# A change to a kernel

A Trainium2 kernel in raw Bass. Each change is traced through the code before it is run; then its result is given, and at the end why.

## The inputs

From the reference program:

~~~python
D_MODEL = 1024
BATCH = 1
SEQ = 1024
DEPTH = 2
DEC_BATCH = 8
DEC_SEQ = 8
PAST_LEN = 512
PAGE_SIZE = 128
N_A_LAYERS = DEPTH // 2
N_B_LAYERS = DEPTH - N_A_LAYERS
D_RNN = (D_MODEL * 5) // 4
RG_BLOCKS = 16
RG_BLOCK_W = D_RNN // RG_BLOCKS
RG_CONV_W = 4
RG_C = 8.0
N_HEADS = 16
HEAD_DIM = 64
Q_BLOCK = 128
D_FF = 3 * D_MODEL
FFN_CONV_W = 3
EPS = 1e-6
kernel_name = 'yoco_rglru_fox_convffn_step'
~~~

The reference program's inputs, by name, type and shape:

~~~text
x_prompt: float32 [1, 1024, 1024]
x_sample: float32 [8, 8, 1024]
c_prompt: float32 [1, 1024]
c_sample: float32 [8, 1024]
cache_k: float32 [40, 128, 16, 64]
cache_v: float32 [40, 128, 16, 64]
cache_logf: float32 [40, 128, 16]
page_table: int32 [8, 4]
state_rglru_conv: float32 [1, 8, 3, 1280]
state_rglru_h: float32 [1, 8, 1280]
state_ffn_conv: float32 [2, 8, 2, 6144]
mod_w: float32 [2, 1024, 6144]
mod_b: float32 [2, 6144]
norm_mix_g: float32 [2, 1024]
norm_ffn_g: float32 [2, 1024]
rg_w_in: float32 [1, 1024, 2560]
rg_conv_w: float32 [1, 4, 1280]
rg_conv_b: float32 [1, 1280]
rg_wa: float32 [1, 16, 80, 80]
rg_ba: float32 [1, 1280]
rg_wx: float32 [1, 16, 80, 80]
rg_bx: float32 [1, 1280]
rg_lambda: float32 [1, 1280]
rg_w_out: float32 [1, 1280, 1024]
kv_norm_g: float32 [1024]
kv_mod_w: float32 [1024, 2048]
kv_mod_b: float32 [2048]
kv_w: float32 [1024, 2064]
kv_b_f: float32 [16]
fa_wq: float32 [1, 1024, 1024]
fa_wo: float32 [1, 1024, 1024]
ffn_w_up: float32 [2, 1024, 6144]
ffn_conv_w: float32 [2, 3, 6144]
ffn_conv_b: float32 [2, 6144]
ffn_w_down: float32 [2, 3072, 1024]
final_norm_g: float32 [1024]
~~~

## The kernel

This version passes the check below. Parts that the changes do not touch are left out, as marked.

~~~python
from contextlib import ExitStack, contextmanager
import concourse.bass as bass
from concourse import mybir
ALU = mybir.AluOpType
ACT = mybir.ActivationFunctionType
F32 = mybir.dt.float32
F32R = mybir.dt.float32r
BF16 = mybir.dt.bfloat16
AX_X = mybir.AxisListType.X
P = 128
D = 1024
KT = D // P
SEQ = 1024
NB, TD = 8, 8
TS = NB * TD
PAD = 2
S0 = SEQ + PAD
T = S0 + TS
PC = S0 // 3
TC = SEQ + TS
# ... lines 21 to 25 left out
FT = D_FF // P
GC = 4
# ... lines 28 to 31 left out
EPS = 1e-6
# ... lines 33 to 56 left out
NORMS = [(mod_at(0, SH1), mod_at(0, SC1)), (mod_at(0, SH2), mod_at(0, SC2)), (KV_SH, KV_SC),
         (mod_at(1, SH1), mod_at(1, SC1)), (mod_at(1, SH2), mod_at(1, SC2)), None]
# ... lines 59 to 76 left out
XW = 4
# ... lines 78 to 87 left out
        done = min(MOD_SLICES, done + (4 if kind == "r" else BURST))
    return done
# ... lines 90 to 95 stand in the diff
    return min(QUARTER * j, T - QUARTER)
U_RG, U_OUT, U_FFN, U_LF, U_D = 2 * RT, 2 * KT, 2 * FT + NG * GC, 2, KT
UNITS_1 = U_RG + U_OUT + U_FFN + U_LF + 3 * U_D
UNITS_2 = U_D + U_FFN
# ... lines 100 to 105 stand in the diff
    def next(self, k=1):
        self.n += k
        return self.n + self.loop
    def now(self):
        return self.n + self.loop
@contextmanager
def rounds(eng, trips, per):
    before = [(c, c.n, c.loop) for c in per]
    with eng.Fori(0, trips) as i:
        for c, k in per.items():
            c.loop = c.loop + i * k
        yield i
    for c, n, loop in before:
        assert c.n - n == per[c], (c.sem, c.n - n, per[c])
        c.n, c.loop = n + per[c] * trips, loop
def trunk(nc, I, O):
# ... lines 122 to 124 left out
    def at(name, off, shape, dt=F32):
        size = 4 if dt != BF16 else 2
        for s in shape[1:]:
            size *= s
        placed.append(off + size)
        assert off + size <= 212832, (name, off + size)
        return nc.alloc_sbuf_tensor_at(name, shape, dt, offset=B0 + off, align_bytes=4)
# ... lines 132 to 139 left out
    TB = T * 4
    O_X, O_HN, O_R3, O_W, O_C = 0, KT * TB, 3 * KT * TB, 3 * KT * TB + 65408, 3 * KT * TB + 65408 + 6 * UNIT * 4
# ... lines 142 to 147 stand in the diff
    WL = w("WL", [P, 2, UNIT], F32R)
    c = Area(O_C, 212832)
    MOD = c("MOD", [P, MT, NV])
    MODB = c("MODB", [P, MT])
    NGAIN = c("NGAIN", [P, 6, KT])
    RS_OFF = c.off
    RS = c("RS", [P, T])
    ID = c("ID", [P, P])
    ONES = c("ONES", [P, P])
    IDB = c("IDB", [P, P], BF16)
    MSKB = c("MSKB", [P, P], BF16)
    RGP = c("RGP", [P, RT, 8])
    SP4 = c("SP4", [P, RT])
    SPT = c("SPT", [P, 4, RT])
    H0 = c("H0", [P, RT, NB])
    KVB = c("KVB", [NH, 1])
    CT = c("CT", [P, KT, NV])
    SG = c("SG", [P, KT, NV])
# ... lines 166 to 171 stand in the diff
    CQ_OFF = c.off
    CQ = c("CQ", [P, KT, NH])
    HST = at("HST", CQ_OFF, [P, RT, NV])
    EA = c("EA", [P, P])
    BM = c("BM", [P, NB])
    MQ = c("MQ", [P, TD])
# ... lines 178 to 182 left out
    CUM_OFF = c.off
    CUM = c("CUM", [NH, SEQ])
    TNS = at("TNS", CUM_OFF, [P, KT, TS])
    CUMM = at("CUMM", CUM_OFF, [P, PAST + TS])
    CUMS = at("CUMS", RS_OFF, [P, PAST + TS])
    MKS = at("MKS", RS_OFF + 4 * (PAST + TS), [P, NB, TS])
    n_ = Area(O_R3, O_W)
    TN = n_("TN", [P, 2, T])
    n_.off = O_R3 + 2 * TB
    SV = n_("SV", [P, 4, QUARTER])
    assert n_.off <= O_R3 + 16384
    n_.off = O_R3 + 2 * GC * TB
    SQ = n_("SQ", [P, 2, T])
    ACC = n_("ACC", [P, T])
    MU = [at(f"MU{n}", O_R3 + (16384 + 4096 * n if n < 4 else 48000 + 4096 * (n - 4)), [P, 2, 512]) for n in range(8)]
    CTP = at("CTP", CUM_OFF + 2048, [P, KT, 32])
# ... lines 199 to 227 left out
    WF = 2 + S0 + NB * (2 + TD)
    FU = f("FU", [P, 2, WF])
    FC = f("FC", [P, 2, T])
    FHALO = f("FHALO", [P, 2 * FT, NB * 2])
    FST = f("FST", [P, 2 * FT, 2 * NV])
    FCW = f("FCW", [P, 2 * FT, 4])
# ... lines 234 to 246 left out
    TQ = kv("TQ", [P, 2, T])
# ... lines 248 to 274 left out
    VB = [a(f"VB{n}", [P, NPG, D]) for n in range(2)]
    OS = a("OS", [P, 2 * P])
# ... lines 277 to 279 left out
    EAK = [w2(f"EAK{e}", [P, P]) for e in range(2)]
    EAP = w2("EAP", [P, P])
    KN = w2("KN", [P, KT, TS])
    VST = w2("VST", [P, KT, TS])
# ... lines 284 to 287 left out
    VN = b("VN", [TS, D])
    SS = [b(f"SS{e}", [P, KEYS]) for e in range(2)]
    PTS = at("PTS", CUM_OFF, [P, NPG + 1, P])
    LFP = CUMM[:, 0:PAST]
    OH = at("OH", O_HN, [P, KT, T], F32R)
    OL = at("OL", O_R3, [P, KT, T], F32R)
    KSC = nc.dram_tensor("k_split", [NH, 2, HD, SEQ], F32, kind="Internal").ap()
# ... lines 295 to 297 left out
    NCS = nc.dram_tensor("logs", [NH, 2, SEQ], F32, kind="Internal").ap()
# ... lines 299 to 306 stand in the diff
        const_rows kq_in0 kq_in1 kq_in2 kq_in3 x_kept x_again v_in0 v_in1 s_ready max_done exp_done inv_done p_normed turned0 turned1 pt_act pt_dve weighed
# ... lines 308 to 310 left out
    S = {n: ctx.enter_context(nc.semaphore(n)) for n in names}
# ... lines 312 to 317 left out
    def req(ap):
        return ap.rearrange("p (b t) -> p b t", b=NB)
    def three(ap):
        return ap.rearrange("p (b x) -> p b x", b=3)
    def prompt(slot, rows=P):
        return three(PS[0:rows, SLOT[slot]:SLOT[slot] + 1536])[:, :, 0:PC]
    def sample(slot, rows=P):
        o = SLOT[slot] + 1024 + SEQ - 2 * PC
        return PS[0:rows, o:o + TS]
    def two(ap):
        return ap.rearrange("p (b x) -> p b x", b=2)
    def two_banks(slot):
# ... lines 330 to 335 stand in the diff
        def weights(first, units, peel, left_out=0):
            k = 0
            if peel:
                for u in range(2):
                    sp.dma_start(WRAW[:, u, :], I["wstream"][u]).then_inc(S[f"w_raw{u}"], 16)
                k = 1
            with sp.Fori(k, units // 2) as i:
# ... lines 343 to 351 stand in the diff
        def first_slice(x):
            if x > 7:
                sp.wait_ge(S["mods_used"], x - 7)
# ... lines 355 to 430 left out
        def keys(k):
            for g, page in enumerate(pages[k]):
                sp.dma_start(KB[k % 3][:, g, :, :], I["cache_k"][page]).then_inc(S[f"kb_in{k % 3}"], 16)
# ... lines 434 to 472 left out
    def _(pool):
# ... lines 474 to 477 left out
        raw, hi = [Count(S["w_raw0"]), Count(S["w_raw1"])], Count(S["pool_hi"])
# ... lines 479 to 495 left out
        def attention():
            for g in range(GROUPS):
                for a, qt in enumerate(TILE_QT[g % 2]):
                    for e in range(2):
# ... lines 500 to 502 left out
                        L = (qt + 1) * P
# ... lines 504 to 520 left out
    def _(pe):
        split = Count(S["split_done"])
        free = [Count(S["free0"]), Count(S["free1"])]
        ready = [S["ready0"], S["ready1"]]
        acc, hn, hh = Count(S["dve_acc"], 2), Count(S["dve_lo"], 1), Count(S["act_hi"])
# ... lines 526 to 531 stand in the diff
            for n, k in enumerate(kts):
                if fresh:
                    pe.wait_ge(fresh.sem, fresh.next())
# ... lines 535 to 541 left out
        def unit_job(u, xh, xl, fresh=None):
            pe.wait_ge(split.sem, split.next())
            pe.wait_ge(free[u].sem, free[u].next())
            job(u, tiles(WH, u), tiles(WL, u), xh, xl, range(KT), fresh=fresh).then_inc(ready[u], 1)
        def two_units(roots_in_psum=True, between=None):
# ... lines 547 to 576 left out
            for k, units in [(k, (0, 1)) for k in range(2, SHARED)] + [(k, (u,)) for u in range(2) for k in range(SHARED, KT)]:
# ... lines 578 to 583 left out
                if units[0] == 0:
                    pe.wait_ge(hn.sem, hn.next())
                for u in units:
# ... lines 587 to 592 stand in the diff
                unit_job(1, xh, xl)
                pairs -= 1
            with rounds(pe, pairs, {split: 2, free[0]: 1, free[1]: 1}):
                for u in range(2):
                    unit_job(u, xh, xl)
        def sums():
# ... lines 599 to 604 left out
            for u in range(2):
                pe.wait_ge(sq.sem, sq.next(1 if u else KT - 1))
                for j in range(4):
                    mm = pe.matmul(PS[32 * j:32 * j + 32, 0:QUARTER], ONES[:, 0:32],
                                   SQ[:, u, quarter(j):quarter(j) + QUARTER], start=False, stop=True, skip_group_check=True)
            mm.then_inc(ready[0], 1)
        def spread():
            pe.wait_ge(rows_done.sem, rows_done.next())
# ... lines 613 to 618 stand in the diff
        def mod_product(x, buf, sem, landed):
# ... lines 620 to 623 left out
                pe.wait_ge(S["mods_tile"], c - 1)
# ... lines 625 to 682 left out
        def out_pair(fresh=None):
            for u in range(2):
                for s in range(2):
                    if u == 0:
                        pe.wait_ge(free[s].sem, free[s].next())
                    pe.wait_ge(split.sem, split.next())
                    job(s, tiles(WH, s), tiles(WL, s), YH, YL, range(RH * u, RH * u + RH), u == 0, u == 1,
                        fresh if s == 0 else None).then_inc(ready[s] if u else S["used_pe"], 1)
# ... lines 691 to 699 stand in the diff
                    pe.wait_ge(act_chunk.sem, chunks)
                    for u in range(2):
                        pe.wait_ge(split.sem, split.next())
# ... lines 703 to 707 left out
            def last_down():
                chunks = act_chunk.next(GC)
                for v in range(4):
# ... lines 711 to 714 left out
                    for part in (range(GC - 1), range(GC - 1, GC)):
                        for s in range(2):
# ... lines 717 to 720 left out
                            at_ = (s * GC + part[0]) * P
                            mm = job(s, lambda n: WH[:, u, at_ + n * P:at_ + (n + 1) * P],
                                     lambda n: WL[:, u, at_ + n * P:at_ + (n + 1) * P], AH, AL, part,
# ... lines 724 to 741 stand in the diff
            for x in (HH, HL):
                for j in range(4):
                    mm = pe.matmul(PS[32 * j:32 * j + NH, 0:LOGQ], LFW[:, k, :],
# ... lines 745 to 751 stand in the diff
            v_kept.next()
            if not first:
                pe.wait_ge(v_kept.sem, v_kept.now())
# ... lines 755 to 759 left out
        turn_values(0, first=True)
# ... lines 761 to 765 left out
        two_units(roots_in_psum=False, between=lambda: turn_values(1))
# ... lines 767 to 898 left out
        turn_back(NB - 1)
# ... lines 900 to 907 stand in the diff
        ready, free = [Count(S["ready0"]), Count(S["ready1"])], [S["free0"], S["free1"]]
        sq_free, x_done, var, tn = Count(S["dve_acc"]), Count(S["x_done"]), Count(S["dve_var"]), Count(S["dve_tn"])
        spread = Count(S["rs_psum"])
        me = Count(S["act_self"])
# ... lines 912 to 915 left out
        def chain(ins):
            ins.then_inc(me.sem, 1)
            act.wait_ge(me.sem, me.next())
        def got(s):
            act.wait_ge(ready[s].sem, ready[s].next())
            act.sem_inc(S["used_act"], 1)
        def squares(made=None):
            with rounds(act, KT // 2, {sq_free: 2} | ({made: 2} if made else {})) as i:
                for u in range(2):
                    if made:
# ... lines 926 to 933 stand in the diff
        def kept(j):
            act.wait_ge(spread.sem, spread.next())
            a, b = QUARTER * j, min(QUARTER * j + QUARTER, T)
# ... lines 937 to 939 left out
        def high(n, tiles=range(KT)):
            for k in tiles:
                sh = NORMS[n][0] + k
                if k == 0 and n != 3:
                    kept(0)
                    for j in range(4):
                        if j < 3:
                            kept(j + 1)
                        act.wait_ge(tn.sem, tn.next())
                        a, b = QUARTER * j, min(QUARTER * j + QUARTER, SEQ)
                        ins = act.activation(HH[:, 0, a:b], TN[:, 0, a:b], ACT.Identity, bias=MOD[:, sh, 0:1])
                        if j in (1, 2):
                            ins.then_inc(S["hi_part"], 1)
                else:
                    act.wait_ge(tn.sem, tn.next())
                    ins = act.activation(HH[:, k, 0:SEQ], (TQ if n == 3 else TN)[:, k % 2, 0:SEQ], ACT.Identity,
                                         bias=MOD[:, sh, 0:1])
                ins.then_inc(S["act_hi"], 1)
                if k == 1:
                    act.wait_ge(S["dve_tns"], n + 1)
                    act.activation(HH[:, :, SEQ:TC], TNS[:], ACT.Copy).then_inc(S["act_his"], 1)
        def norm(n, sums=True):
# ... lines 962 to 974 stand in the diff
        conv_free, pair_free, tanh_ = Count(S["conv_free"]), Count(S["pair_free"]), Count(S["act_tanh"])
        for jt in range(2):
            act.dma_start(GW[:, jt], I["rg_gate_w"][jt]).then_inc(S[f"gate_w{jt}"], 16)
# ... lines 978 to 1034 left out
        for s in range(2):
            ready[s].next(KT // 2)
        act_rdy = Count(S["act_ready"])
# ... lines 1038 to 1054 stand in the diff
                act.activation(AH[:, c, 0:TC], FC[:, 0, 0:TC], ACT.Copy).then_inc(S["f_hi"], 1)
            def down():
                for s in range(2):
# ... lines 1058 to 1068 stand in the diff
                with rounds(act, GC - 1, ones) as c:
# ... lines 1070 to 1081 stand in the diff
        v_turned, v_kept = Count(S["v_turned"]), Count(S["v_kept"])
        def staged(s, where):
# ... lines 1084 to 1088 left out
        def halves_out(s, to, i):
            act.wait_ge(free[s], ready[s].now() + 1)
            for half in range(2):
                src = (SLO if half else SHI)
# ... lines 1093 to 1108 stand in the diff
        chain(act.activation(LE[:], LA[:], ACT.Exp, scale=-1.0))
        act.activation(LE[:], LE[:], ACT.Ln, bias=ONES[0:NH, 0:1]).then_inc(S["lf_e"], 1)
        act.wait_ge(S["lf_ready"], 1)
        act.dma_start(O["lf"], LF[:]).then_inc(S["lf_out"], 16)
# ... lines 1113 to 1121 stand in the diff
            act.wait_ge(v_turned.sem, v_turned.next())
            act.wait_ge(vout[u].sem, vout[u].next(16))
# ... lines 1124 to 1240 left out
        heads_back(NB - 1)
# ... lines 1242 to 1248 stand in the diff
            kept(j)
# ... lines 1250 to 1254 left out
    def _(dve):
        ready, free = [Count(S["ready0"]), Count(S["ready1"])], [S["free0"], S["free1"]]
        sq, root, hi = Count(S["act_sq"]), Count(S["act_root"]), Count(S["act_hi"])
        roots = Count(S["rs_root"])
        accs, los = Count(S["dve_acc"], 2), Count(S["dve_lo"], 1)
        me = Count(S["dve_self"])
        TT, TSC, STT = dve.tensor_tensor, dve.tensor_scalar, dve.scalar_tensor_tensor
        def chain(ins):
            ins.then_inc(me.sem, 1)
            dve.wait_ge(me.sem, me.next())
        def got(s):
            dve.wait_ge(ready[s].sem, ready[s].next())
        def add_square(u):
# ... lines 1268 to 1280 stand in the diff
            chain(TT(z, z, v, ALU.mult))
            STT(y, z, 1.5, y, ALU.add, ALU.mult).then_inc(S["rs_rows"], 1)
        def first_scaled(n):
            for j in range(4):
                a, b = QUARTER * j, min(QUARTER * j + QUARTER, SEQ)
                dve.wait_ge(root.sem, root.next())
                STT(TN[:, 0, a:b], X[:, 0, a:b], MOD[:, NORMS[n][1], 0:1], RS[:, a:b], ALU.mult, ALU.mult)\
                    .then_inc(S["dve_tn"], 1)
# ... lines 1289 to 1295 stand in the diff
            chain(TT(TNS[:], X[:, :, S0:T], RS[:, S0:T].unsqueeze(1).broadcast_to([P, KT, TS]), ALU.mult))
            t = TNS[:].rearrange("p k (b t) -> p k b t", b=NB)
            by, plus = (MOD[:, c:c + KT, 1:NV].unsqueeze(3).broadcast_to([P, KT, NB, TD]) for c in (sc, sh))
            chain(TT(t, t, by, ALU.mult))
            TT(t, t, plus, ALU.add).then_inc(S["dve_tns"], 1)
# ... lines 1301 to 1308 stand in the diff
            los.next()
        def norm(n, sums=True):
            if sums:
                rms()
            if n != 3:
                first_scaled(n)
            else:
                scaled(n, 0)
            scaled(n, 1)
# ... lines 1318 to 1323 stand in the diff
        def residual(s, k, gate, per_unit=1):
            got(s)
# ... lines 1326 to 1334 left out
        dve.sem_inc(S["dve_acc"], 2)
        dve.sem_inc(S["dve_lo"], 1)
# ... lines 1337 to 1365 stand in the diff
        chain(dve.memset(ACC[:], 0.0))
# ... lines 1367 to 1369 left out
            dve.tensor_copy(MROW[:], PS[:, o:o + STRIP]).then_inc(S["mods_row"], 1)
# ... lines 1371 to 1376 left out
              .then_inc(S["mods_tile"], 1)
# ... lines 1378 to 1382 left out
        dve.sem_inc(free[1], 1)
# ... lines 1384 to 1392 stand in the diff
        chain(gained(0))
        norm(0, sums=False)
        def all_mods():
            dve.wait_ge(S["mods_tile"], CHUNKS)
# ... lines 1397 to 1480 left out
        def residuals(gate, per_unit=1):
# ... lines 1482 to 1499 stand in the diff
        xdone = Count(S["x_done"])
        dve.wait_ge(xdone.sem, xdone.next(KT))
# ... lines 1502 to 1508 stand in the diff
            def taps(n):
# ... lines 1510 to 1538 left out
            with rounds(dve, NG - 1, {ready[0]: 8, ready[1]: 8, me: GC * 5 + KT,
# ... lines 1540 to 1543 left out
                with rounds(dve, GC - 1, ones) as c:
# ... lines 1545 to 1554 stand in the diff
            for j in range(4):
# ... lines 1556 to 1570 left out
        k_hi = Count(S["k_hi"])
        def keys_low(s):
            got(s)
            dve.wait_ge(k_hi.sem, k_hi.next(2))
            TT(SLO[:, s, 0:2 * PC].rearrange("p (b x) -> p b x", b=2), prompt(s)[:, 0:2, :],
               SHI[:, s, 0:2 * PC].rearrange("p (b x) -> p b x", b=2).bitcast(F32), ALU.subtract)
            TT(SLO[:, s, 2 * PC:SEQ], prompt(s)[:, 2, 0:SEQ - 2 * PC], SHI[:, s, 2 * PC:SEQ].bitcast(F32),
               ALU.subtract).then_inc(free[s], 1)
        def queries_low(s):
# ... lines 1580 to 1582 left out
            STT(SLO[:, s, 0:2 * PC].rearrange("p (b x) -> p b x", b=2), prompt(s)[:, 0:2, :], c,
# ... lines 1584 to 1594 stand in the diff
            ready[s].next(KT // 2)
        dve.wait_ge(S["lf_out"], 16)
        dve.wait_ge(S["cum_out"], 32)
        norm(3, sums=False)
# ... lines 1599 to 1714 left out
N_CONSTS = 11
# ... lines 1716 to 1735 left out
    def ffn(l):
        up, dn = a["ffn_w_up"][l], a["ffn_w_down"][l]
        def pair(n):
            return [unit(cols(up, P * n, P * n + P)), unit(cols(up, D_FF + P * n, D_FF + P * n + P))]
        def down(g):
            r0 = g * GC * P
            return [unit(*(cols(dn, P * o, P * o + P, r0, r0 + GC * P) for o in (2 * v, 2 * v + 1))) for v in range(4)]
        out = []
        for g in range(NG):
            out += pair(GC * g)
            if g:
                out += down(g - 1)
            for c in range(1, GC):
                out += pair(GC * g + c)
        return out + down(NG - 1)
# ... lines 1751 to 1771 left out
    par = np.stack([chan(v) for v in (*a["rg_conv_w"][0], a["rg_conv_b"][0], a["rg_ba"][0], a["rg_bx"][0],
                                      a["rg_lambda"][0])], 2)
# ... lines 1774 to 1812 left out
    arrays, ins, outs = {}, {}, {}
    for name, v in _layouts(inputs).items():
        arrays[f"in_{name}"] = np.ascontiguousarray(v)
        ins[name] = nc.dram_tensor(f"in_{name}", v.shape, mybir.dt.from_np(v.dtype), kind="ExternalInput").ap()
# ... lines 1817 to 1832 left out
~~~

## The check

Each version is built for the chip and then run in the instruction-level simulator with its race detector on. The run must end, and the outputs must be finite and agree with the reference within bounds. A version can fail by a data race, a semaphore race, a deadlock, NaN or inf, wrong values, a read of memory that it has not written, or a refusal by the build. The simulator fills memory that was never written with NaN and refuses most reads of bytes that still belong to an earlier tile.

## Change 1, to the kernel above

~~~diff
--- before.py
+++ after.py
@@ -90,6 +90,12 @@
 def chunk_ended(item):
     a, b = (slices_done(x) // KT for x in (item, item + 1))
     return 2 + a if b > a else None
+RAW_HI = {1: (0, 1, 2, 3, 4, 10, 11, 12), 2: tuple(range(KT)), 4: tuple(range(KT, 2 * KT))}
+RAW_LO = {1: (8, 9, 5, 6, 7, 13, 14, 15), 2: tuple(range(KT, 2 * KT)), 4: tuple(range(KT))}
+RAW_ORDER = (1, 2, 4)
+ROOT_ORDER = (3, 0, 1, 2)
+def raw_needed(n, k):
+    return max(r for r in range(KT) for t in (RAW_HI[n][r], RAW_LO[n][r]) if t in (k, KT + k)) + 1
 QUARTER = 273
 ROOT_AT = (0, 1536, 2048, 2560)
 def quarter(j):
@@ -100,6 +106,7 @@
 SHARED = 5
 PIECES = ((0, PC), (PC, 2 * PC), (2 * PC, TC))
 LOGQ = TC // 4
+RAW_PIECES = ((0, PC), (PC, 2 * PC), (2 * PC, SEQ))
 class Count:
     def __init__(self, sem, n=0):
         self.sem, self.n, self.loop = sem, n, 0
@@ -142,6 +149,7 @@
     X = at("X", O_X, [P, KT, T])
     HH = at("HH", O_HN, [P, KT, T], F32R)
     HL = at("HL", O_HN + KT * TB, [P, KT, T], F32R)
+    HN = at("HN", O_HN, [P, 2 * KT, T], F32R)
     w = Area(O_W, O_C)
     WRAW = w("WRAW", [P, 2, UNIT])
     WH = w("WH", [P, 2, UNIT], F32R)
@@ -166,6 +174,7 @@
     ZERO = c("ZERO", [P, 1])
     WARM = c("WARM", [P, 1])
     TINY = c("TINY", [P, 1])
+    SHC = c("SHC", [P, 2])
     NM = c("NM", [P, 4])
     SUM = c("SUM", [P, 4])
     RI = c("RI", [P, 4])
@@ -299,8 +308,9 @@
     PS = ctx.enter_context(nc.psum_tensor("PS", [P, 8 * 512], F32))
     SLOT = (0, 1536)
     names = """w_raw0 w_raw1 pool_hi split_done used_pe used_act used_dve ready0 ready1 free0 free1
-        mu0 mu1 mu2 mu3 mu4 mu5 mu6 mu7 ms0 ms1 ms2 ms3 ms4 ms5 mods_used consts filled sigmoid silu mods_row mods_turned mods_tile mods_done lam_exp sp_done x_in
+        mu0 mu1 mu2 mu3 mu4 mu5 mu6 mu7 ms0 ms1 ms2 ms3 ms4 ms5 mods_used c_in consts filled sigmoid silu mods_row mods_turned mods_tile mods_done lam_exp sp_done x_in
         act_sq dve_acc dve_var rs_root rs_rows rs_psum act_root hi_part act_his act_hi dve_tn dve_tns dve_lo act_self dve_self
+        raw_hi raw_lo raw_main raw_scaled raw_shift raw_used raw_smp sums_done
         rg_halo gate_w0 gate_w1 conv_free xc_ready act_tanh act_sqrt pair_free late_done hn_free
         y_hi y_ready x_done x_back rst_out ffn_in ffn_out f_conv f_gelu f_prod f_hi act_ready
         kv_out0 kv_out1 k_hi split_out0 split_out1 v_staged v_turned v_kept v_out0 v_out1 lf_w lf_logits lf_e lf_ready lf_out cum_out q_ready
@@ -330,6 +340,8 @@
         return two(PS[:, SLOT[slot]:SLOT[slot] + 1024])[:, :, 0:PC]
     def third_bank(slot):
         return PS[:, SLOT[slot] + 1024:SLOT[slot] + 1024 + TC - 2 * PC]
+    def third_prompt(slot):
+        return PS[:, SLOT[slot] + 1024:SLOT[slot] + 1024 + SEQ - 2 * PC]
     block = ctx.enter_context(nc.Block())
     @block.sync
     def _(sp):
@@ -343,9 +355,7 @@
                 for u in range(2):
                     sp.wait_ge(S["split_done"], first + i * 2 + u - 1 - left_out)
                     sp.dma_start(WRAW[:, u, :], I["wstream"][i * 2 + first + u]).then_inc(S[f"w_raw{u}"], 16)
-        for dst, src in ((CT, "cT"), (MODB, "mod_b"), (NGAIN, "gains"), (ID, "ident"), (CQ, "mask"),
-                         (RGP, "rg_par"), (H0, "rg_h0"), (KVB, "kv_b"), (EA, "pick_head"), (BM, "req_rows"), (MQ, "pick_q")):
-            sp.dma_start(dst[:], I[src]).then_inc(S["consts"], 16)
+        sp.dma_start(CT[:], I["cT"]).then_inc(S["c_in"], 16)
         def mod_slice(x):
             c, k = x // KT, x % KT
             return I["mod_w"].rearrange("(c i h) p k x -> c h p k i x", i=2, h=2)[c, k // 4][:, k % 4]
@@ -526,6 +536,8 @@
         sq, rows_done = Count(S["act_sq"]), Count(S["rs_rows"])
         part, his = Count(S["hi_part"]), Count(S["act_his"])
         act_chunk = Count(S["act_ready"], 1)
+        raw_hi, raw_lo, kept = Count(S["raw_hi"]), Count(S["raw_lo"]), Count(S["act_root"])
+        samples_in = Count(S["raw_smp"])
         def tiles(t, u):
             return lambda n: t[:, u, n * P:(n + 1) * P]
         def job(slot, wh, wl, xh, xl, kts, first=True, last=True, fresh=None):
@@ -587,6 +599,80 @@
                     mm = part_of(k, u, (0, 1, 2), True)
                     if k == KT - 1:
                         mm.then_inc(ready[u], 1)
+        def raw_units(n):
+            def part(u, k, w_, x, tiles_of, first, last):
+                for c, (lo, hi) in enumerate(RAW_PIECES):
+                    o = SLOT[u] + 512 * c
+                    mm = pe.matmul(PS[:, o:o + hi - lo], w_[:, u, k * P:(k + 1) * P], HN[:, tiles_of[n][k], lo:hi],
+                                   start=first, stop=last)
+                return mm
+            def high(u, k):
+                part(u, k, WH, HN, RAW_HI, k == 0, False)
+                part(u, k, WL, HN, RAW_HI, False, False)
+            def low(u, k):
+                return part(u, k, WH, HN, RAW_LO, False, k == KT - 1)
+            def samples_and_shift(u):
+                o = SLOT[u] + 1024 + SEQ - 2 * PC
+                for k in range(KT):
+                    for w_, x in ((WH, HH), (WL, HH), (WH, HL)):
+                        mm = pe.matmul(PS[:, o:o + T - SEQ], w_[:, u, k * P:(k + 1) * P], x[:, k, SEQ:T], start=False,
+                                       stop=k == KT - 1 and x is HL, skip_group_check=True)
+                mm.then_inc(S["raw_shift"], 1)
+            def square_sums():
+                pe.wait_ge(acc.sem, acc.next(KT - 2))
+                acc.next(2)
+                for j in range(4):
+                    pe.matmul(PS[32 * j:32 * j + 32, 3072:3072 + QUARTER], ONES[:, 0:32],
+                              ACC[:, quarter(j):quarter(j) + QUARTER], start=True, stop=True, skip_group_check=True)
+                for u in range(2):
+                    pe.wait_ge(sq.sem, sq.next(1 if u else KT - 1))
+                    for j in range(4):
+                        mm = pe.matmul(PS[32 * j:32 * j + 32, 3072:3072 + QUARTER], ONES[:, 0:32],
+                                       SQ[:, u, quarter(j):quarter(j) + QUARTER], start=False, stop=True,
+                                       skip_group_check=True)
+                mm.then_inc(S["sums_done"], 1)
+            def spread_two(half):
+                if half:
+                    pe.wait_ge(kept.sem, kept.next(2))
+                    kept.next(2)
+                else:
+                    pe.wait_ge(rows_done.sem, rows_done.next())
+                for i in range(2):
+                    j, o = ROOT_ORDER[2 * half + i], 3072 + 512 * i
+                    pe.matmul(PS[:, o:o + QUARTER], ONES[32 * j:32 * j + 1, :], SV[32 * j:32 * j + 1, 2, :],
+                              start=True, stop=True).then_inc(S["rs_psum"], 1)
+            hh.next(KT)
+            his.next()
+            for u in range(2):
+                pe.wait_ge(split.sem, split.next())
+            pe.wait_ge(free[0].sem, free[0].next())
+            for k in range(KT):
+                pe.wait_ge(raw_hi.sem, raw_hi.next())
+                high(0, k)
+                if k == 3:
+                    square_sums()
+            pe.wait_ge(free[1].sem, free[1].next())
+            for k in range(KT // 2):
+                high(1, k)
+                if k % 2:
+                    spread_two(k // 2)
+            for k in range(KT):
+                pe.wait_ge(raw_lo.sem, raw_lo.next())
+                mm = low(0, k)
+            mm.then_inc(S["raw_main"], 1)
+            for k in range(KT // 2):
+                low(1, k).then_inc(S["raw_used"], 1)
+            for k in range(KT // 2, KT):
+                if k == KT // 2 + 1:
+                    pe.wait_ge(samples_in.sem, samples_in.next())
+                    pe.wait_ge(S["raw_scaled"], 2 * RAW_ORDER.index(n) + 1)
+                    samples_and_shift(0)
+                high(1, k)
+                mm = low(1, k)
+                if k < KT - 1:
+                    mm.then_inc(S["raw_used"], 1)
+            mm.then_inc(S["raw_main"], 1)
+            samples_and_shift(1)
         def proj(xh, xl, pairs, fresh=None):
             if fresh:
                 unit_job(0, xh, xl, fresh)
@@ -613,6 +699,7 @@
             for j, o in enumerate(ROOT_AT):
                 pe.matmul(PS[:, o:o + QUARTER], ONES[32 * j:32 * j + 1, :], SV[32 * j:32 * j + 1, 2, :],
                           start=True, stop=True).then_inc(S["rs_psum"], 1)
+            kept.next(4)
         def norm():
             sums()
             spread()
@@ -691,9 +778,9 @@
         out_pair(y)
         with rounds(pe, KT // 2 - 1, {split: 4, free[0]: 1, free[1]: 1}):
             out_pair()
-        def ffn():
-            def up(pairs):
-                proj(HH, HL, pairs)
+        def ffn(n):
+            def up(pairs, fresh=None):
+                proj(HH, HL, pairs, fresh)
             def down():
                 chunks = act_chunk.next(GC)
                 with rounds(pe, 2, {split: 2, free[0]: 2, free[1]: 2}):
@@ -724,18 +811,18 @@
                                      first=part[0] == 0, last=part[0] > 0)
                             if part[0]:
                                 mm.then_inc(ready[s], 1)
-            two_units()
-            up(GC - 1)
+            raw_units(n)
+            up(GC - 1, hn)
             with rounds(pe, NG - 1, {split: 12, free[0]: 8, free[1]: 8, act_chunk: GC}):
                 for u in range(2):
                     unit_job(u, HH, HL)
                 down()
                 up(GC - 1)
             last_down()
-        norm()
-        ffn()
-        norm()
-        two_units()
+        ffn(1)
+        raw_units(2)
+        unit_job(0, HH, HL, hn)
+        unit_job(1, HH, HL)
         pe.wait_ge(S["lf_w"], 16)
         pe.wait_ge(free[0].sem, free[0].next())
         for k in range(KT):
@@ -745,7 +832,7 @@
                                    x[:, k, LOGQ * j:LOGQ * j + LOGQ].bitcast(F32),
                                    start=k == 0 and x is HH, stop=k == KT - 1 and x is HL, skip_group_check=True)
         mm.then_inc(ready[0], 1)
-        proj(HH, HL, KT // 2 - 1)
+        proj(HH, HL, KT // 2 - 2)
         v_staged, v_kept = Count(S["v_staged"]), Count(S["v_kept"], -1)
         def turn_values(u, first=False):
             pe.wait_ge(v_staged.sem, v_staged.next())
@@ -900,8 +987,7 @@
         pe.wait_ge(S["os_ready"], NB)
         pe.wait_ge(S["o_ready"], KT)
         proj(OH, OL, KT // 2)
-        norm()
-        ffn()
+        ffn(4)
         norm()
     @block.scalar
     def _(act):
@@ -926,8 +1012,9 @@
                         act.wait_ge(made.sem, made.next())
                     act.wait_ge(sq_free.sem, sq_free.next())
                     act.activation(SQ[:, u, :], X[:, i * 2 + u, :], ACT.Square).then_inc(S["act_sq"], 1)
-        def roots():
-            ready[0].next()
+        def roots(own_ready=True):
+            if own_ready:
+                ready[0].next()
             act.activation(WARM[:], ONES[:, 0:1], ACT.Abs_reciprocal_sqrt)
             act.wait_ge(var.sem, var.next())
             act.activation(SV[:, 2, :], SV[:, 0, :], ACT.Abs_reciprocal_sqrt).then_inc(S["rs_root"], 1)
@@ -962,13 +1049,53 @@
             if sums:
                 roots()
             high(n)
-        act.wait_ge(S["consts"], 16 * N_CONSTS)
+        raw_scaled, raw_shift = Count(S["raw_scaled"]), Count(S["raw_shift"])
+        def square(u, k):
+            act.wait_ge(x_done.sem, x_done.next())
+            act.wait_ge(sq_free.sem, sq_free.next())
+            act.activation(SQ[:, u, :], X[:, k, :], ACT.Square).then_inc(S["act_sq"], 1)
+        def raw_high(n, k, tile):
+            act.activation(HN[:, tile, 0:SEQ], X[:, k, 0:SEQ], ACT.Copy, scale=MOD[:, NORMS[n][1] + k, 0:1])\
+               .then_inc(S["raw_hi"], 1)
+        def shifted(u):
+            act.wait_ge(raw_shift.sem, raw_shift.next())
+            act.sem_inc(S["used_act"], 1)
+            act.wait_ge(raw_scaled.sem, raw_scaled.next())
+            o = SLOT[u] + 1024 + TC - 2 * PC
+            chain(act.activation(SHC[:], PS[:, o:o + 2], ACT.Copy))
+            act.activation(two_banks(u), two_banks(u), ACT.Identity, bias=SHC[:, 0:1])
+            act.activation(third_prompt(u), third_prompt(u), ACT.Identity, bias=SHC[:, 0:1]).then_inc(ready[u].sem, 1)
+        def raw_norm(n, beside):
+            roots(own_ready=False)
+            for i, j in enumerate(ROOT_ORDER):
+                act.wait_ge(spread.sem, spread.next())
+                a, b = QUARTER * j, min(QUARTER * j + QUARTER, T)
+                o = 3072 + 512 * (i % 2) + a - quarter(j)
+                act.activation(RS[:, a:b], PS[:, o:o + b - a], ACT.Copy).then_inc(S["act_root"], 1)
+            act.wait_ge(S["dve_tns"], n + 1)
+            sh = NORMS[n][0]
+            act.activation(HH[:, :, TC:T], MOD[:, sh:sh + KT, 0:1].broadcast_to([P, KT, T - TC]), ACT.Copy)
+            act.activation(HH[:, :, SEQ:TC], TNS[:], ACT.Copy).then_inc(S["act_his"], 1)
+            for k in range(KT):
+                act.wait_ge(S["raw_used"], (KT - 1) * RAW_ORDER.index(n) + min(raw_needed(n, k), KT - 1))
+                if raw_needed(n, k) == KT:
+                    act.wait_ge(S["raw_main"], 2 * RAW_ORDER.index(n) + 2)
+                act.wait_ge(tn.sem, tn.next())
+                act.activation(HH[:, k, 0:SEQ], (TQ if n == 2 else TN)[:, k % 2, 0:SEQ], ACT.Identity,
+                               bias=MOD[:, sh + k, 0:1]).then_inc(S["act_hi"], 1)
+                if k in beside:
+                    beside[k]()
+        for dst, src in ((ID, "ident"), (MODB, "mod_b"), (NGAIN, "gains"), (RGP, "rg_par"), (CQ, "mask"),
+                         (H0, "rg_h0"), (KVB, "kv_b"), (EA, "pick_head"), (BM, "req_rows"), (MQ, "pick_q")):
+            act.dma_start(dst[:], I[src]).then_inc(S["consts"], 16)
+        act.wait_ge(S["c_in"], 16)
+        act.activation(SG[:], CT[:], ACT.Sigmoid).then_inc(S["sigmoid"], 1)
         act.wait_ge(S["filled"], 3)
-        act.activation(SG[:], CT[:], ACT.Sigmoid).then_inc(S["sigmoid"], 1)
+        act.wait_ge(S["x_in"], 16)
+        squares()
+        act.wait_ge(S["consts"], 16 * (N_CONSTS - 1))
         chain(act.activation(SPT[:, 0, :], RGP[:, :, 7], ACT.Abs))
         act.activation(SPT[:, 1, :], SPT[:, 0, :], ACT.Exp, scale=-1.0).then_inc(S["lam_exp"], 1)
-        act.wait_ge(S["x_in"], 16)
-        squares()
         norm(0)
         act.dma_start(RHALO[:], I["rg_halo"]).then_inc(S["rg_halo"], 16)
         act.wait_ge(S["rg_halo"], 16)
@@ -1038,17 +1165,29 @@
         conv, prod = Count(S["f_conv"]), Count(S["f_prod"])
         loads, stores = Count(S["ffn_in"]), Count(S["ffn_out"])
         def ffn(layer):
+            def up_out(n, s):
+                fu = FU[:, s, 2 + S0:WF].rearrange("p (b t) -> p b t", b=NB)
+                act.activation(three(FU[:, s, 2:2 + S0]), prompt(s), ACT.Copy)
+                act.activation(fu[:, :, 2:2 + TD], req(sample(s)), ACT.Copy)
+                act.activation(fu[:, :, 0:2], FHALO[:, n + FT * s, :].rearrange("p (b t) -> p b t", b=NB), ACT.Copy)
+            def tap_out(n, s):
+                par = dict(scale=FCW[:, n + FT * s, 2:3], bias=FCW[:, n + FT * s, 3:4])
+                act.activation(two(FC[:, s, 0:2 * PC]), two_banks(s), ACT.Identity, **par)
+                act.activation(FC[:, s, 2 * PC:TC], third_bank(s), ACT.Identity, **par).then_inc(free[s], 1)
             def chunk(n, c):
                 act.wait_ge(act_rdy.sem, act_rdy.next())
                 for s in range(2):
                     got(s)
-                    fu = FU[:, s, 2 + S0:WF].rearrange("p (b t) -> p b t", b=NB)
-                    act.activation(three(FU[:, s, 2:2 + S0]), prompt(s), ACT.Copy)
-                    act.activation(fu[:, :, 2:2 + TD], req(sample(s)), ACT.Copy)
-                    act.activation(fu[:, :, 0:2], FHALO[:, n + FT * s, :].rearrange("p (b t) -> p b t", b=NB), ACT.Copy)
-                    par = dict(scale=FCW[:, n + FT * s, 2:3], bias=FCW[:, n + FT * s, 3:4])
-                    act.activation(two(FC[:, s, 0:2 * PC]), two_banks(s), ACT.Identity, **par)
-                    act.activation(FC[:, s, 2 * PC:TC], third_bank(s), ACT.Identity, **par).then_inc(free[s], 1)
+                    up_out(n, s)
+                    tap_out(n, s)
+                gated(c)
+            def first_up(s):
+                if s == 0:
+                    act.wait_ge(act_rdy.sem, act_rdy.next())
+                    act.wait_ge(loads.sem, loads.next(32))
+                act.wait_ge(ready[s].sem, ready[s].next())
+                up_out(0, s)
+            def gated(c):
                 act.wait_ge(conv.sem, conv.next())
                 act.activation(FC[:, 0, 0:TC], FC[:, 0, 0:TC], ACT.Gelu_apprx_tanh).then_inc(S["f_gelu"], 1)
                 act.wait_ge(prod.sem, prod.next())
@@ -1058,11 +1197,20 @@
                     ready[s].next(KT // 2)
             act.dma_start(FHALO[:], I["ffn_halo"][layer]).then_inc(S["ffn_in"], 16)
             act.dma_start(FCW[:], I["ffn_par"][layer]).then_inc(S["ffn_in"], 16)
-            norm(1 if layer == 0 else 4)
-            act.wait_ge(loads.sem, loads.next(32))
+            n = 1 if layer == 0 else 4
+            if n == 1:
+                act.wait_ge(S["used_pe"], KT)
+                for k in range(KT - 2):
+                    raw_high(n, k, RAW_HI[n][k])
+            for k in range(KT - 2, KT):
+                square(k % 2, k)
+                raw_high(n, k, RAW_HI[n][k])
+            raw_norm(n, {0: lambda: shifted(0), 1: lambda: first_up(0), 2: lambda: tap_out(0, 0),
+                         4: lambda: shifted(1), 5: lambda: first_up(1), 6: lambda: tap_out(0, 1)})
+            gated(0)
             ones = {ready[0]: 1, ready[1]: 1, act_rdy: 1, conv: 1, prod: 1}
-            with rounds(act, GC, ones) as c:
-                chunk(c, c)
+            with rounds(act, GC - 1, ones) as c:
+                chunk(c + 1, c + 1)
             with rounds(act, NG - 1, {ready[0]: 8, ready[1]: 8, act_rdy: GC, conv: GC, prod: GC}) as g:
                 chunk(g * GC + GC, 0)
                 down()
@@ -1070,12 +1218,19 @@
                     chunk(g * GC + c + (GC + 1), c + 1)
             down()
             x_done.next((NG - 1) * KT)
-            squares(x_done)
+            if layer == 0:
+                with rounds(act, KT // 2, {sq_free: 2, x_done: 2}) as i:
+                    for u in range(2):
+                        square(u, i * 2 + u)
+                        raw_high(2, i * 2 + u, i * 2 + u)
+            else:
+                squares(x_done)
             act.dma_start(O["fst"][layer], FST[:]).then_inc(S["ffn_out"], 16)
             act.wait_ge(stores.sem, stores.next(16))
-        squares(x_done)
+        with rounds(act, KT // 2 - 1, {sq_free: 2, x_done: 2}) as i:
+            for u in range(2):
+                square(u, i * 2 + u)
         ffn(0)
-        norm(2)
         out = [Count(S[f"kv_out{n}"]) for n in range(2)]
         parts = [Count(S[f"split_out{n}"]) for n in range(2)]
         vout = [Count(S[f"v_out{n}"]) for n in range(2)]
@@ -1093,16 +1248,27 @@
                 for e in range(2):
                     act.dma_start(to[i * 4 + (2 * s + e), half], src[HD * e:HD * e + HD, s, :].bitcast(F32))\
                        .then_inc(parts[s].sem, 16)
-        def keys(s, i):
-            got(s)
+        def key_high(s):
             act.wait_ge(parts[s].sem, parts[s].next(64))
             act.activation(SHI[:, s, 0:2 * PC].rearrange("p (b x) -> p b x", b=2), prompt(s)[:, 0:2, :], ACT.Copy)
             act.activation(SHI[:, s, 2 * PC:SEQ], prompt(s)[:, 2, 0:SEQ - 2 * PC], ACT.Copy).then_inc(S["k_hi"], 1)
+        def key_staged(s, i):
             staged(s, O["kv"][i * 2 + s])
             act.sem_inc(S["k_hi"], 1)
+        def keys(s, i):
+            got(s)
+            key_high(s)
+            key_staged(s, i)
             halves_out(s, KSC, i)
+        def first_key(s):
+            shifted(s)
+            act.wait_ge(ready[s].sem, ready[s].next())
+            key_high(s)
+        raw_norm(2, {0: lambda: first_key(0), 1: lambda: key_staged(0, 0), 3: lambda: halves_out(0, KSC, 0),
+                     4: lambda: first_key(1), 5: lambda: key_staged(1, 0)})
+        halves_out(1, KSC, 0)
         for s in range(2):
-            keys(s, 0)
+            keys(s, 1)
         ready[0].next()
         act.wait_ge(S["lf_logits"], 1)
         chain(act.activation(LA[:], LZ[:], ACT.Abs))
@@ -1113,9 +1279,9 @@
         act.wait_ge(S["lf_ready"], 4)
         act.dma_start(NCS[:, 0, :], LH[:].bitcast(F32)).then_inc(S["cum_out"], 16)
         act.dma_start(NCS[:, 1, :], LL[:].bitcast(F32)).then_inc(S["cum_out"], 16)
-        with rounds(act, KT // 2 - 1, {ready[0]: 1, ready[1]: 1, me: 2} | {o: 16 for o in out} | {o: 64 for o in parts}) as i:
+        with rounds(act, KT // 2 - 2, {ready[0]: 1, ready[1]: 1, me: 2} | {o: 16 for o in out} | {o: 64 for o in parts}) as i:
             for s in range(2):
-                keys(s, i + 1)
+                keys(s, i + 2)
         for n in range(2):
             act.wait_ge(parts[n].sem, parts[n].now() + 64)
         def values_split(u, pair):
@@ -1242,7 +1408,10 @@
         for s in range(2):
             ready[s].next(KT // 2)
         act.wait_ge(S["os_ready"], NB)
-        squares(x_done)
+        with rounds(act, KT // 2 - 1, {sq_free: 2, x_done: 2}) as i:
+            for u in range(2):
+                square(u, i * 2 + u)
+                raw_high(4, i * 2 + u, i * 2 + u + KT)
         ffn(1)
         roots()
         for j in range(4):
@@ -1268,13 +1437,22 @@
             dve.wait_ge(sq.sem, sq.next())
             TT(ACC[:], ACC[:], SQ[:, u, :], ALU.add).then_inc(accs.sem, 1)
             dve.wait_ge(accs.sem, accs.next())
-        def rms():
-            got(0)
+        sums_done = Count(S["sums_done"])
+        def variance(raw=False):
+            if raw:
+                dve.wait_ge(sums_done.sem, sums_done.next())
+            else:
+                got(0)
             sq.next(2)
             dve.sem_inc(accs.sem, 2)
             accs.next(2)
+            o = 3072 if raw else 0
+            TSC(SV[:, 0, :], PS[:, o:o + QUARTER], 1.0 / D, EPS, ALU.mult, ALU.add).then_inc(S["dve_var"], 1)
+        def rms():
+            variance()
+            newton()
+        def newton():
             v, r, y, z = (SV[:, n, :] for n in range(4))
-            TSC(v, PS[:, 0:QUARTER], 1.0 / D, EPS, ALU.mult, ALU.add).then_inc(S["dve_var"], 1)
             dve.wait_ge(var.sem, var.next())
             dve.wait_ge(roots.sem, roots.next())
             chain(STT(z, y, -0.5, y, ALU.mult, ALU.mult))
@@ -1289,7 +1467,7 @@
             dve.sem_inc(free[0], 1)
         def scaled(n, k):
             sc = NORMS[n][1] + k
-            STT((TQ if n == 3 else TN)[:, k % 2, 0:SEQ], X[:, k, 0:SEQ], MOD[:, sc, 0:1], RS[:, 0:SEQ], ALU.mult, ALU.mult)\
+            STT((TQ if n in (2, 3) else TN)[:, k % 2, 0:SEQ], X[:, k, 0:SEQ], MOD[:, sc, 0:1], RS[:, 0:SEQ], ALU.mult, ALU.mult)\
                 .then_inc(S["dve_tn"], 1)
         def scaled_samples(n):
             sh, sc = NORMS[n]
@@ -1301,8 +1479,8 @@
         def lowered(n, k):
             dve.wait_ge(hi.sem, hi.next())
             sh = NORMS[n][0] + k
-            ins = STT(HL[:, k, 0:SEQ], (TQ if n == 3 else TN)[:, k % 2, 0:SEQ], MOD[:, sh, 0:1], HH[:, k, 0:SEQ].bitcast(F32), ALU.add, ALU.subtract)
-            if k == 0:
+            ins = STT(HL[:, k, 0:SEQ], (TQ if n in (2, 3) else TN)[:, k % 2, 0:SEQ], MOD[:, sh, 0:1], HH[:, k, 0:SEQ].bitcast(F32), ALU.add, ALU.subtract)
+            if k == 0 and n not in RAW_ORDER:
                 dve.wait_ge(S["act_his"], n + 1)
                 ins = TT(HL[:, :, SEQ:TC], TNS[:], HH[:, :, SEQ:TC].bitcast(F32), ALU.subtract)
             ins.then_inc(los.sem, 1)
@@ -1318,6 +1496,44 @@
             scaled_samples(n)
             for k in range(KT):
                 lowered(n, k)
+                if k + 2 < KT:
+                    dve.wait_ge(los.sem, los.now())
+                    scaled(n, k + 2)
+        raw_hi = Count(S["raw_hi"])
+        def raw_low(n, k, high, low):
+            dve.wait_ge(raw_hi.sem, raw_hi.next())
+            STT(HN[:, low, 0:SEQ], X[:, k, 0:SEQ], MOD[:, NORMS[n][1] + k, 0:1], HN[:, high, 0:SEQ].bitcast(F32),
+                ALU.mult, ALU.subtract).then_inc(S["raw_lo"], 1)
+        def rooted(n, u):
+            dve.wait_ge(S["raw_shift" if u else "raw_main"], 2 * RAW_ORDER.index(n) + u + 1)
+            TT(two_banks(u), two_banks(u), two(RS[:, 0:2 * PC]), ALU.mult)
+            TT(third_prompt(u), third_prompt(u), RS[:, 2 * PC:SEQ], ALU.mult).then_inc(S["raw_scaled"], 1)
+        def raw_norm(n, beside):
+            def lows(tiles):
+                for k in tiles:
+                    raw_low(n, k, RAW_HI[n][k], RAW_LO[n][k])
+            lows(range(KT - 2, KT) if n == 2 else range(3))
+            variance(raw=True)
+            if n != 2:
+                lows((3,))
+            newton()
+            if n != 2:
+                lows(range(4, KT))
+            dve.wait_ge(root.sem, root.next())
+            scaled_samples(n)
+            dve.wait_ge(root.sem, root.next(3))
+            sh = NORMS[n][0]
+            dve.wait_ge(S["act_his"], n + 1)
+            TT(HL[:, :, SEQ:TC], TNS[:], HH[:, :, SEQ:TC].bitcast(F32), ALU.subtract)
+            TT(HL[:, :, TC:T], MOD[:, sh:sh + KT, 0:1].broadcast_to([P, KT, T - TC]), HH[:, :, TC:T].bitcast(F32),
+               ALU.subtract).then_inc(S["raw_smp"], 1)
+            rooted(n, 0)
+            scaled(n, 0)
+            scaled(n, 1)
+            for k in range(KT):
+                lowered(n, k)
+                if k in beside:
+                    beside[k]()
                 if k + 2 < KT:
                     dve.wait_ge(los.sem, los.now())
                     scaled(n, k + 2)
@@ -1337,29 +1553,30 @@
         dve.sem_inc(S["conv_free"], 1)
         dve.sem_inc(S["pair_free"], 1)
         dve.sem_inc(S["act_ready"], 1)
-        dve.wait_ge(S["consts"], 16 * N_CONSTS)
         chain(dve.memset(CTP[:], 0.0))
-        chain(dve.tensor_copy(IDB[:], ID[:]))
-        chain(dve.tensor_copy(MSKB[:], CQ[:].rearrange("p q h -> p (q h)")))
+        dve.wait_ge(S["c_in"], 16)
         dve.wait_ge(S["sigmoid"], 1)
         TT(CTP[:, :, 0:NV], CT[:], SG[:], ALU.mult).then_inc(S["silu"], 1)
-        lam = RGP[:, :, 7]
-        dve.wait_ge(S["lam_exp"], 1)
-        e, z, z2, acc_ = SPT[:, 1, :], SPT[:, 2, :], SPT[:, 3, :], SPT[:, 0, :]
-        chain(TSC(z, e, 2.0, None, ALU.add))
-        chain(dve.reciprocal(z, z))
-        chain(TT(z, z, e, ALU.mult))
-        chain(TT(z2, z, z, ALU.mult))
-        chain(dve.memset(acc_, 1.0 / 17))
-        for n in (15, 13, 11, 9, 7, 5, 3, 1):
-            chain(TT(acc_, acc_, z2, ALU.mult))
-            chain(TSC(acc_, acc_, 1.0 / n, None, ALU.add))
-        chain(TT(acc_, acc_, z, ALU.mult))
-        chain(TSC(z, lam, -1.0, 0.0, ALU.mult, ALU.max))
-        chain(TSC(acc_, acc_, 8.0, None, ALU.mult))
-        chain(STT(SP4[:], z, 4.0, acc_, ALU.mult, ALU.add))
-        TSC(SPT[:, 1, :], SP4[:], -2.0, None, ALU.mult).then_inc(S["sp_done"], 1)
         dve.sem_inc(free[0], 1)
+        def lambda_tables():
+            chain(dve.tensor_copy(IDB[:], ID[:]))
+            chain(dve.tensor_copy(MSKB[:], CQ[:].rearrange("p q h -> p (q h)")))
+            lam = RGP[:, :, 7]
+            dve.wait_ge(S["lam_exp"], 1)
+            e, z, z2, acc_ = SPT[:, 1, :], SPT[:, 2, :], SPT[:, 3, :], SPT[:, 0, :]
+            chain(TSC(z, e, 2.0, None, ALU.add))
+            chain(dve.reciprocal(z, z))
+            chain(TT(z, z, e, ALU.mult))
+            chain(TT(z2, z, z, ALU.mult))
+            chain(dve.memset(acc_, 1.0 / 17))
+            for n in (15, 13, 11, 9, 7, 5, 3, 1):
+                chain(TT(acc_, acc_, z2, ALU.mult))
+                chain(TSC(acc_, acc_, 1.0 / n, None, ALU.add))
+            chain(TT(acc_, acc_, z, ALU.mult))
+            chain(TSC(z, lam, -1.0, 0.0, ALU.mult, ALU.max))
+            chain(TSC(acc_, acc_, 8.0, None, ALU.mult))
+            chain(STT(SP4[:], z, 4.0, acc_, ALU.mult, ALU.add))
+            TSC(SPT[:, 1, :], SP4[:], -2.0, None, ALU.mult).then_inc(S["sp_done"], 1)
         def gained(n):
             blk = MOD[:, NORMS[n][1]:NORMS[n][1] + KT, :]
             return STT(blk, blk, 1.0, NGAIN[:, n, :].unsqueeze(2).broadcast_to([P, KT, NV]), ALU.add, ALU.mult)
@@ -1384,9 +1601,11 @@
         dve.wait_ge(S["x_in"], 16)
         for k in range(KT - 2):
             add_square(k % 2)
+        dve.wait_ge(S["consts"], 16 * (N_CONSTS - 1))
         mod_rows(0)
         rms()
         mod_tiles(0)
+        lambda_tables()
         mod_rows(1)
         mod_tiles(1)
         dve.wait_ge(S["mods_tile"], 2)
@@ -1482,18 +1701,25 @@
             with rounds(dve, KT // 2, {ready[0]: 1, ready[1]: 1, me: 2}) as i:
                 for s in range(2):
                     residual(s, i * 2 + s, gate, per_unit)
-        def last_residuals(gate, per_unit=1):
+        def last_residuals(gate, per_unit=1, early=False):
+            def low(k):
+                if early:
+                    raw_low(2, k, k, k + KT)
             chain(dve.memset(ACC[:], 0.0))
             residual(0, 0, gate, per_unit)
             residual(1, 1, gate, per_unit)
             add_square(0)
-            with rounds(dve, KT // 2 - 2, {ready[0]: 1, ready[1]: 1, me: 2, sq: 2, accs: 2}) as i:
+            low(0)
+            with rounds(dve, KT // 2 - 2, {ready[0]: 1, ready[1]: 1, me: 2, sq: 2, accs: 2} | ({raw_hi: 2} if early else {})) as i:
                 residual(0, i * 2 + 2, gate, per_unit)
                 add_square(1)
+                low(i * 2 + 1)
                 residual(1, i * 2 + 3, gate, per_unit)
                 add_square(0)
+                low(i * 2 + 2)
             residual(0, KT - 2, gate, per_unit)
             add_square(1)
+            low(KT - 3)
             residual(1, KT - 1, gate, per_unit)
         dve.wait_ge(S["y_ready"], RT)
         last_residuals(mod_at(0, G1))
@@ -1502,7 +1728,8 @@
         gel, fhi, loads = Count(S["f_gelu"]), Count(S["f_hi"]), Count(S["ffn_in"])
         def ffn(layer):
             gate = mod_at(layer, G2)
-            norm(1 if layer == 0 else 4)
+            n = 1 if layer == 0 else 4
+            raw_norm(n, {3: lambda: rooted(n, 1)})
             dve.wait_ge(S["dve_lo"], KT * (2 if layer == 0 else 5) + 1)
             chain(dve.memset(FU[:, :, 0:2], 0.0))
             dve.wait_ge(loads.sem, loads.next(32))
@@ -1545,10 +1772,9 @@
                     taps(g * GC + c + (GC + 1))
                     finish(c + 1)
             dve.wait_ge(S["act_ready"], FT * (layer + 1) + 1)
-            last_residuals(gate, 2)
+            last_residuals(gate, 2, early=layer == 0)
             dve.wait_ge(xdone.sem, xdone.next(NG * KT))
         ffn(0)
-        norm(2)
         def forget_logs():
             got(0)
             dve.memset(LF[:, SEQ:S0], 0.0)
@@ -1584,11 +1810,13 @@
                 SHI[:, s, 0:2 * PC].rearrange("p (b x) -> p b x", b=2).bitcast(F32), ALU.mult, ALU.subtract)
             STT(SLO[:, s, 2 * PC:SEQ], prompt(s)[:, 2, 0:SEQ - 2 * PC], c, SHI[:, s, 2 * PC:SEQ].bitcast(F32),
                 ALU.mult, ALU.subtract).then_inc(free[s], 1)
+        raw_norm(2, {1: lambda: keys_low(0), 3: lambda: rooted(2, 1)})
         dve.wait_ge(S["dve_lo"], 3 * KT + 1)
+        keys_low(1)
         for s in range(2):
             keys_low(s)
         forget_logs()
-        with rounds(dve, KT // 2 - 1, {ready[0]: 1, ready[1]: 1, k_hi: 4}):
+        with rounds(dve, KT // 2 - 2, {ready[0]: 1, ready[1]: 1, k_hi: 4}):
             for s in range(2):
                 keys_low(s)
         for s in range(2):
~~~

### Trace

1. Hunks in order.
- Tables `RAW_HI`, `RAW_LO`, `RAW_ORDER`, `ROOT_ORDER`, `raw_needed`; `RAW_PIECES` ends at `SEQ`.
- `HN` names the 16 tiles of `HH`+`HL`; `SHC` holds 8 bytes a partition; semaphores `c_in`, `raw_*`, `sums_done`.
- SP loads only `CT`; ACT loads ten constants.
- PE: `raw_units` replaces `norm()`+`two_units()` for norms 1, 2, 4; roots and sums use banks 6 and 7; the log product moves after a second key pair.
- ACT: `square`, `raw_high`, `shifted`, `raw_norm`; first chunk and key interleaved.
- DVE: `variance`/`newton`, `raw_low`, `rooted`, `raw_norm`, `TQ` for norm 2, `lambda_tables` moved, `early` lows.

2. Constants. ACT issues 10 DMAs on `consts`; printed waits are `16 * (N_CONSTS - 1)` = 160. `CT` has `c_in`; ACT and DVE both wait 16. Does PE still see `ID` loaded? DVE waits `consts` before `mod_rows(0)`, whose copy increments `mods_row`, the signal that a mod row can be turned. The turning lines and any other wait on `consts` are left out.

3. Startup order. ACT now does `squares()` before `lam_exp`. Eight squares need `dve_acc` up to 8: 2 at the start plus six `add_square`. DVE does those before its `consts` wait and before `lambda_tables()`, so ACT reaches `lam_exp` without needing DVE's lambda work. No cycle. `lambda_tables` overwrites `SPT[:,0]` only after `lam_exp`.

4. Counts of raw tiles. For norm 1, ACT issues `raw_high` k=0..5, then square 6, high 6, square 7, high 7: 8 on `raw_hi`. For norm 2 four rounds give 8. For norm 4 three rounds give 6 and `ffn(1)` gives 2, at tiles k+8, which is `RAW_HI[4]`. DVE for norm 2: `low(0)`, loop 1,2 then 3,4, then `low(5)`, then `range(6, 8)`: 8. For the others 3+1+4 = 8. `rounds` carries `raw_hi: 2` only when `early`, which matches.

5. Do early high tiles overwrite operands of the output projection? Norm 4 writes tiles 8..15; `OH` is tiles 0..7 and `OL` starts at `O_R3`, after tile 15. Norm 1 waits `used_pe >= KT`: four `out_pair` calls, two `u == 0` jobs each, give 8 when the first five y tiles of the last pair are read. Tiles 0..4 and 10..12 are the first halves if `YH` is tiles 0..9 and `YL` follows. The placement of `YH` and `YL` is left out. The low tiles 8, 9, 5.. are written only after all eight residuals, so after the PE has finished.

6. Square sums. PE waits `dve_acc` for 2+6, then `act_sq` 7 and 8, and writes bank 6. `start=True` per 32-row quadrant clears only that quadrant's bits, as the Trainium skill's PSUM page states, so the following `start=False` products add. DVE reads bank 6 after `sums_done`. PE writes it again only after `rs_rows`, which follows that read.

7. Spread. `ROOT_ORDER = (3, 0, 1, 2)`: PE writes j=3 in bank 6 and j=0 in bank 7; the second half waits two `act_root`. ACT reads `3072 + 512 * (i % 2)`, the same pairing. For j=3, a=819, `quarter(3)`=817, offset 2, 271 columns to 1090. `scaled_samples` needs RS[1026:1090], which lies in j=3, the first root copied. `spread()` adds `kept.next(4)`, keeping the count right for the ordinary norms.

8. PSUM third bank. The prompt occupies columns 0..339 of it, samples 340..403, shift 404..405. `start=True` on the prompt piece clears the bank's bits, so the first sample product overwrites and later ones add. ACT takes the shift from `1024 + TC - 2 * PC`, i.e. column 404, where the last two columns of `HH`/`HL` hold the shift vector. Both are written before `raw_smp`: ACT's pair before `act_his`, DVE's pair with `raw_smp` on the last.

9. Bank conflicts. Slot 0: `raw_main` 1, DVE scales, `raw_scaled` 1, PE samples, `raw_shift` 1, ACT adds the shift, `ready[0]`. Slot 1: PE finishes samples, `raw_shift` 2, DVE scales, `raw_scaled` 2, ACT. One engine at a time per slot. Later norms use 2, 4 as the base from `RAW_ORDER.index(n)`. `SHC` is shared, but its copy is chained and slot 1's `shifted` comes after ACT waited for `ready[0]`.

10. Overwriting raw tiles. PE increments `raw_used` 4+3 = 7 per norm, the `KT - 1` stride. Norm 1 `raw_needed`: 1, 2, 6, 7, 8, 6, 7, 8. For k=2, tile 10 is high row 5, so 6 is right; for k=4, tile 12 is row 7, so `raw_main` 2 is needed. Norms 2 and 4 give k+1. PE has finished all slot 0 reads of raw tiles before slot 1's first low product. DVE writes `HL` tile k only after `act_hi` of k, so it inherits the wait.

11. Is there a deadlock? PE at k=5 of slot 1 waits `raw_smp` and `raw_scaled` 1; DVE supplies both before any lowered tile. ACT k=0 needs `raw_used` 1, then `shifted(0)` needs PE's k=5, which needs nothing later from ACT. DVE beside 3 waits `raw_shift` 2 after lowered(3), which needs ACT k=3, at most `raw_used` 7, given without slot 1's scaling. ACT beside 4 then has `raw_scaled` 2. It closes.

12. FFN first chunk. `first_up` and `tap_out` take one `act_rdy` and one release per slot; three more chunks make `GC`. `FU` is written beside k=1 while `TN` is live: their areas are partly left out, but `AH` is written only in `gated(0)`, after DVE's `f_conv`, which follows all lowered tiles. `ready` and `free` each lose the old sums pair together.

13. Keys. ACT beside 0 gives `k_hi` 1, beside 1 gives 2; DVE `keys_low(0)` beside 1 waits 2. ACT `halves_out(0)` beside 3 waits `free[0]`, already given. Slot 1 gives 4 by the end of ACT's beside 5; DVE takes it after `raw_norm`. Key pairs: 1+1+2 = 4 on PE, ACT and DVE. PE computes logs after pair 1; ACT does `keys(s, 1)` then `ready[0].next()`; DVE does two `keys_low`, then `forget_logs`. They agree.

14. Log weights. PE now needs units 2 and 3 before `lf_w`. If loading later raw weights waited for the log product, this would hang; the loader lines are left out, and the printed log product takes no `split_done`.

15. `hn`, `hh`, `his`: raw norms skip `hi_part` on both sides, advance `act_hi` by 8 and `act_his` by 1, and the next `unit_job` consumes 8 `dve_lo`. `TN`/`TQ` choice agrees in `scaled`, `lowered` and ACT for norm 2. `TQ` and `SHI` are live together; the offset of `SHI` is left out.

16. Weighing. No printed count or order fails. The riskiest new access is the overwrite of a raw tile still being read by slot 1, closed by `act.wait_ge(S["raw_used"], ...)` with the `raw_main` wait for row 8. Residual risk lies in left-out waits on `consts`, the log weight loader and buffer placement. The forecast is a pass.

Verdict before the run: it passes the check (chance of passing: 72 in 100).

### Result

The version passed the check. It also gave the right result on a Trainium2 chip.

## Why change 1 passed

A near version failed with a data race:

~~~text
PsumBankConflict: PSUM bank conflict (core 0): DVE READ(PS) and the earlier PE WRITE(PS) both use PSUM bank 2, partitions 0-31, and nothing orders them: the earlier instruction is PE instruction #2999 and engine DVE is only synchronized with PE instructions through #2980.
Prior Instruction I-5336 :  PE Matmult out=[dt.float32@PS_set+1364:[[4096, 128], [1, 66]]] in=[dt.float32r@HH_50_set+3204:[[8720, 128], [1, 66]], dt.float32r@WH_54_set+256:[[2048, 128], [1, 128]]] start_tensor_calc=False stop_tensor_calc=False tile_size=(128, 128) tile_position=(0, 0) 
[cut]
~~~

From that version to this one:

~~~diff
--- before.py
+++ after.py
@@ -663,7 +663,9 @@
             for k in range(KT // 2):
                 low(1, k).then_inc(S["raw_used"], 1)
-            pe.wait_ge(samples_in.sem, samples_in.next())
-            samples_and_shift(0)
             for k in range(KT // 2, KT):
+                if k == KT // 2 + 1:
+                    pe.wait_ge(samples_in.sem, samples_in.next())
+                    pe.wait_ge(S["raw_scaled"], 2 * RAW_ORDER.index(n) + 1)
+                    samples_and_shift(0)
                 high(1, k)
                 mm = low(1, k)
@@ -1504,5 +1506,5 @@
                 ALU.mult, ALU.subtract).then_inc(S["raw_lo"], 1)
         def rooted(n, u):
-            dve.wait_ge(S["raw_main"], 2 * RAW_ORDER.index(n) + u + 1)
+            dve.wait_ge(S["raw_shift" if u else "raw_main"], 2 * RAW_ORDER.index(n) + u + 1)
             TT(two_banks(u), two_banks(u), two(RS[:, 0:2 * PC]), ALU.mult)
             TT(third_prompt(u), third_prompt(u), RS[:, 2 * PC:SEQ], ALU.mult).then_inc(S["raw_scaled"], 1)
~~~

The tightest place is bank 2, the third bank of slot 0. PE puts the samples and the shift in its columns 340 to 405, and DVE multiplies its columns 0 to 339 by `RS` in place. Different columns do not help: a Trainium skill page says that two engines collide per bank and 32-partition quadrant.

In the near version PE waited only for `samples_in`. DVE increments `raw_smp` just before `rooted(n, 0)`, so both engines could be in the bank together. The message shows this. Its PE write starts at 1364 = 1024 + 340 and is 66 wide, from `HH` at 3204 = 2 * 1090 + 1024. That is the k = 2 product of `samples_and_shift(0)`. The DVE instruction is not printed in full; it is likely the `third_prompt(0)` product.

This version adds `pe.wait_ge(S["raw_scaled"], 2 * RAW_ORDER.index(n) + 1)`, so DVE finishes first. In slot 1 the order is reversed. DVE used to wait for `raw_main`, which PE raises before `samples_and_shift(1)`; it now waits for the second `raw_shift`. The message does not show that second pair; the code gives it. ACT's `shifted` waits for both `raw_shift` and `raw_scaled`.

The trace in hindsight. The forecast was right. Step 9 decided it: it sets out the PE, DVE and ACT order for each slot, and those are the lines by which the near version differs. Step 11 adds that the new waits form no cycle. Step 16 ranks the raw tile overwrite as riskiest, while the near failure lay in the PSUM order of step 9.

The recount gives 340 + 64 + 2 columns, 7 `raw_used` per norm and needs of 1, 2, 6, 7, 8, 6, 7, 8.

Left-out lines limited steps 2, 5, 12, 14 and 15: other `consts` waits, the places of `YH`, `YL` and `SHI`, the area of `TN` against `FU`, and the loader. The pass settles these doubts for this version.

To carry over. When one engine scales a PSUM bank in place while TensorE still has other columns of that bank to write, check for a wait between the two in each slot, in whichever order they come. A semaphore raised before the in-place work, or before the last matmul into that bank, does not order them.
